# A change to a kernel

A Trainium2 kernel in Tile. Each change is traced through the code before it is run; then its result is given, and at the end why.

## The inputs

From the reference program:

~~~python
D_MODEL = 2048
BATCH = 1
SEQ = 512
DEPTH = 1
D_MIX = D_MODEL
ATTN_WIDTH = D_MIX // 2
CONV_WIDTH = D_MIX - ATTN_WIDTH
HEAD_DIM = 128
N_ATTN_HEADS = ATTN_WIDTH // HEAD_DIM
CONV_KERNEL = 31
Q_BLOCK = 128
RMS_EPS = 1e-6
LN_EPS = 1e-5
IN_SPLITS = [ATTN_WIDTH, 2 * ATTN_WIDTH, 3 * ATTN_WIDTH, 4 * ATTN_WIDTH,
             4 * ATTN_WIDTH + CONV_WIDTH, 4 * ATTN_WIDTH + 2 * CONV_WIDTH]
D_IN = 4 * ATTN_WIDTH + 3 * CONV_WIDTH
kernel_name = "hybrid_stickbreak_conformer_layer"
_drawn_inputs = setup_inputs
def setup_inputs(seed: int = 0) -> dict:
    key = jax.random.key(seed)
    ks = jax.random.split(key, 11)
    x = jax.random.normal(ks[0], (BATCH, SEQ, D_MODEL), jnp.float32)
    g_pre = 1.0 + 0.02 * jax.random.normal(ks[1], (D_MODEL,), jnp.float32)
    w_in = jax.random.normal(ks[2], (D_MODEL, D_IN), jnp.float32) * D_MODEL ** -0.5
    conv_w = jax.random.normal(ks[3], (CONV_KERNEL, 1, CONV_WIDTH), jnp.float32) * CONV_KERNEL ** -0.5
    conv_b = 0.02 * jax.random.normal(ks[4], (CONV_WIDTH,), jnp.float32)
    ln_g = 1.0 + 0.02 * jax.random.normal(ks[5], (CONV_WIDTH,), jnp.float32)
    ln_b = 0.02 * jax.random.normal(ks[6], (CONV_WIDTH,), jnp.float32)
    w_pw2 = jax.random.normal(ks[7], (CONV_WIDTH, CONV_WIDTH), jnp.float32) * CONV_WIDTH ** -0.5
    b_pw2 = 0.02 * jax.random.normal(ks[8], (CONV_WIDTH,), jnp.float32)
    w_out = jax.random.normal(ks[9], (D_MIX, D_MODEL), jnp.float32) * D_MIX ** -0.5
    g_post = 1.0 + 0.02 * jax.random.normal(ks[10], (D_MODEL,), jnp.float32)
    return {"x": x, "g_pre": g_pre, "w_in": w_in, "conv_w": conv_w, "conv_b": conv_b,
            "ln_g": ln_g, "ln_b": ln_b, "w_pw2": w_pw2, "b_pw2": b_pw2,
            "w_out": w_out, "g_post": g_post}
def setup_inputs(seed=0):
    import zlib
    import numpy as np
    out = dict(_drawn_inputs(seed))
    spreads = {}
    factors = {'conv_b': 2.804, 'ln_g': 4.752, 'ln_b': 5.604, 'b_pw2': 3.722, 'g_post': 4.055}
    for name, (base, spread) in spreads.items():
        noise = np.random.default_rng([zlib.crc32(name.encode()), seed]).standard_normal(out[name].shape)
        drawn = base * np.exp(spread * noise) if base else spread * noise
        out[name] = __import__('jax').numpy.asarray(drawn.astype(out[name].dtype))
    for name, factor in factors.items():
        out[name] = (out[name] * factor).astype(out[name].dtype)
    return out
~~~

## The kernel

This version passes the check below.

~~~python
import math
from collections import deque
from contextlib import ExitStack, nullcontext
from functools import partial
import concourse.bass as bass
import concourse.tile as tile
from concourse import mybir
from concourse._compat import with_exitstack
from concourse.masks import make_identity
F32 = mybir.dt.float32
F32R = mybir.dt.float32r
AF = mybir.ActivationFunctionType
ALU = mybir.AluOpType
P = 128
S = 512
D = 2048
KT = D // P
NT = S // P
WID = 1024
CT = WID // P
NH = 8
TAPS = 31
RMS_EPS = 1e-6
LN_EPS = 1e-5
QK_SCALE = 1.0 / math.sqrt(128.0)
LN_EXP = "natural_log_exp_and_others"
C_Q, C_K, C_V, C_ZA, C_U, C_G, C_ZC = (i * WID for i in range(7))
Z_OFF = {3: 0, 2: 512, 0: 896, 1: 1024}
A_OFF = {0: 0, 1: 512, 3: 896, 2: 1024}
ZW = 1280
SOFTMAX_TICKS, SPLIT_TICKS = 4, 2
LATER = 300
SUMS_FROM = 8
@with_exitstack
def hybrid_layer(
    ctx: ExitStack,
    tc: tile.TileContext,
    x: bass.AP,
    g_pre: bass.AP,
    w_in: bass.AP,
    conv_w: bass.AP,
    conv_b: bass.AP,
    ln_g: bass.AP,
    ln_b: bass.AP,
    w_pw2: bass.AP,
    b_pw2: bass.AP,
    w_out: bass.AP,
    g_post: bass.AP,
    out: bass.AP,
):
    nc = tc.nc
    xf = x.flatten_outer_dims()
    of = out.flatten_outer_dims()
    const = ctx.enter_context(tc.tile_pool(name="const", bufs=1))
    act8 = ctx.enter_context(tc.tile_pool(name="act8", bufs=8))
    raws = ctx.enter_context(tc.tile_pool(name="raws", bufs=2))
    his = ctx.enter_context(tc.tile_pool(name="his", bufs=2))
    los = ctx.enter_context(tc.tile_pool(name="los", bufs=2))
    t2p = ctx.enter_context(tc.tile_pool(name="t2p", bufs=32))
    small = ctx.enter_context(tc.tile_pool(name="small", bufs=4))
    dram = ctx.enter_context(tc.tile_pool(name="dram", bufs=1, space=bass.MemoryType.DRAM))
    mmp = ctx.enter_context(tc.tile_pool(name="mmp", bufs=4, space=bass.MemoryType.PSUM))
    start = ExitStack()
    trp = start.enter_context(tc.tile_pool(name="trp", bufs=4, space=bass.MemoryType.PSUM))
    early = start.enter_context(tc.tile_pool(name="early", bufs=1))
    att = ExitStack()
    def t2(name, dt=F32):
        return t2p.tile([P, S], dt, tag="t2", name=name)
    def late(name, dt=F32):
        return late_pool.tile([P, S], dt, tag="late", name=name)
    def mm(name):
        return mmp.tile([P, S], F32, tag="mm", name=name)
    def f32(ap):
        return ap.bitcast(F32)
    def split(hi, lo, src, scale=None):
        if scale is None:
            nc.scalar.activation(hi, src, AF.Copy)
            nc.vector.tensor_tensor(out=lo, in0=src, in1=f32(hi), op=ALU.subtract)
        else:
            nc.scalar.activation(hi, src, AF.Copy, scale=scale)
            nc.vector.scalar_tensor_tensor(
                out=lo, in0=src, scalar=scale, in1=f32(hi), op0=ALU.mult, op1=ALU.subtract
            )
    def rsqrt_table(y, v):
        nc.scalar.activation(y, v, AF.Ln)
        nc.scalar.activation(y, y, AF.Exp, scale=-0.5)
    def rsqrt_step(y, v, t):
        if v.shape[1] == 1:
            nc.vector.scalar_tensor_tensor(
                out=t, in0=y, scalar=v, in1=y, op0=ALU.mult, op1=ALU.mult
            )
        else:
            nc.vector.tensor_tensor(out=t, in0=y, in1=y, op=ALU.mult)
            nc.vector.tensor_tensor(out=t, in0=t, in1=v, op=ALU.mult)
        nc.vector.tensor_scalar(out=t, in0=t, scalar1=-0.5, scalar2=1.5, op0=ALU.mult, op1=ALU.add)
        nc.vector.tensor_tensor(out=y, in0=y, in1=t, op=ALU.mult)
    def rsqrt(y, v, t):
        rsqrt_table(y, v)
        rsqrt_step(y, v, t)
    nc.scalar.preload_act_table_set(LN_EXP)
    ident = const.tile([P, P], F32, name="ident")
    make_identity(nc, ident)
    pick = const.tile([4, 4, P], F32R, name="pick")
    for j in range(4):
        nc.gpsimd.tensor_copy(pick[:, j, :], ident[:4, j : j + 1].to_broadcast([4, P]))
    mean_f = const.tile([P, 1], F32, name="mean_f")
    nc.gpsimd.memset(mean_f, 1.0 / WID)
    mean_w = const.tile([P, P], F32R, name="mean_w")
    nc.gpsimd.tensor_copy(mean_w, mean_f.to_broadcast([P, P]))
    xts = []
    def load_x(m):
        tiles = [t2(f"x{m}_{j}") for j in range(4)]
        for j in range(4):
            nc.sync.dma_start(tiles[j], xf[m * P : (m + 1) * P, j * S : (j + 1) * S])
        xts.append(tiles)
    h_hi = [act8.tile([P, 4, S], F32R, tag="act", name=f"h_hi{j}") for j in range(4)]
    h_lo = [act8.tile([P, 4, S], F32R, tag="act", name=f"h_lo{j}") for j in range(4)]
    g_rows = early.tile([4, S], F32, name="g_rows")
    nc.sync.dma_start(g_rows, g_pre.rearrange("(j c) -> j c", j=4))
    load_x(0)
    g_bc = []
    def broadcast_g():
        g_hi, g_lo = (
            early.tile([4, S], F32R, name=f"g_{part}") for part in ("hi", "lo")
        )
        split(g_hi, g_lo, g_rows)
        copies = []
        for j in range(4):
            g_bc.append(t2(f"g_bc{j}"))
            ps = trp.tile([P, S], F32, tag="tr", name=f"g_ps{j}")
            nc.tensor.matmul(ps, pick[:, j, :], g_hi, start=True, stop=False)
            nc.tensor.matmul(ps, pick[:, j, :], g_lo, start=False, stop=True)
            copies.append(lambda j=j, ps=ps: nc.vector.tensor_copy(g_bc[j], ps))
        return copies
    NV = TAPS + 4
    V_CB, V_LG, V_LB, V_PB = TAPS, TAPS + 1, TAPS + 2, TAPS + 3
    vec = const.tile([P, CT, NV], F32, name="vec")
    rows = early.tile([NV, WID], F32, name="rows")
    def load_vectors():
        nc.sync.dma_start(rows[0:TAPS, :], conv_w.rearrange("k o c -> (k o) c"))
        for i, src in ((V_CB, conv_b), (V_LG, ln_g), (V_LB, ln_b), (V_PB, b_pw2)):
            nc.sync.dma_start(rows[i : i + 1, :], src[None, :])
    def turn_vectors():
        ps = trp.tile([P, S], F32, tag="tr", name="vec_ps")
        for c in range(CT):
            nc.tensor.transpose(
                ps[:, c * NV : (c + 1) * NV], rows[:, c * P : (c + 1) * P], ident[:NV, :NV],
            )
        nc.vector.tensor_copy(
            vec, ps[:, : CT * NV].rearrange("p (c v) -> p c v", v=NV)
        )
    sums = [small.tile([P, 4], F32, tag="ss", name=f"ss{m}") for m in range(NT)]
    def square(m, j):
        junk = early.tile([P, S], F32, tag="junk", bufs=2, name=f"junk{m}_{j}")
        nc.scalar.activation(junk, xts[m][j], AF.Square, accum_out=sums[m][:, j : j + 1])
    roots = {}
    def root_table(m):
        v = small.tile([P, 1], F32, tag="v", name=f"v{m}")
        y = small.tile([P, 1], F32, tag="y", name=f"y{m}")
        nc.vector.reduce_sum(out=v, in_=sums[m], axis=mybir.AxisListType.X)
        nc.vector.tensor_scalar(
            out=v, in0=v, scalar1=1.0 / D, scalar2=RMS_EPS, op0=ALU.mult, op1=ALU.add
        )
        rsqrt_table(y, v)
        roots[m] = y, v
    def root(m):
        y, v = roots[m]
        rsqrt_step(y, v, small.tile([P, 1], F32, tag="t", name=f"t{m}"))
        return y
    def scale_x(m, j, y):
        xt = xts[m][j]
        nc.vector.scalar_tensor_tensor(
            out=xt, in0=xt, scalar=y, in1=g_bc[j], op0=ALU.mult, op1=ALU.mult
        )
    def turn_x(m, j):
        ps = trp.tile([P, S], F32, tag="tr", name=f"xT{m}_{j}")
        for i in range(4):
            cs = slice(i * P, (i + 1) * P)
            nc.tensor.transpose(ps[:, cs], xts[m][j][:, cs], ident)
        src = ps.rearrange("p (i t) -> p i t", i=4)
        ms = slice(m * P, (m + 1) * P)
        hi, lo = h_hi[j][:, :, ms], h_lo[j][:, :, ms]
        nc.scalar.activation(hi, src, AF.Copy)
        return lambda: nc.vector.tensor_tensor(out=lo, in0=src, in1=f32(hi), op=ALU.subtract)
    floor = [0]
    def stream(src, kn, name, ahead=2000):
        ahead = min(ahead, tc.cur_priority - floor[0])
        with tc.high_priority(offset=ahead) if ahead > 0 else nullcontext():
            raw, hi, lo = fetch(src, kn, name)
            split(hi, lo, raw)
        return hi, lo
    def fetch(src, kn, name):
        n = src.shape[1]
        raw = raws.tile([P, kn, n], F32, tag="raw", name=f"r_{name}")
        hi = his.tile([P, kn, n], F32R, tag="hi", name=f"h_{name}")
        lo = los.tile([P, kn, n], F32R, tag="lo", name=f"l_{name}")
        nc.sync.dma_start(raw, src.rearrange("(k p) c -> p k c", p=P))
        return raw, hi, lo
    steps = []
    latest = [None]
    class Step:
        def __init__(self, load, units):
            self.load, self.units = load, units
    def mm3(ps, w, a, first, last):
        (wh, wl), (ah, al) = w, a
        nc.tensor.matmul(ps, wh, ah, start=first, stop=False)
        nc.tensor.matmul(ps, wh, al, start=False, stop=False)
        latest[0] = nc.tensor.matmul(ps, wl, ah, start=False, stop=last).ins
    def h_at(k, lo=0, hi=S):
        return h_hi[k // 4][:, k % 4, lo:hi], h_lo[k // 4][:, k % 4, lo:hi]
    def pair(c0, post, name):
        ps = {}
        def unit(half, i):
            def go(w):
                hi, lo = w
                if half == 0:
                    ps[i] = mm(f"{name}_{i}")
                cs = slice(i * P, (i + 1) * P)
                for k in range(8):
                    mm3(
                        ps[i], (hi[:, k, cs], lo[:, k, cs]), h_at(half * 8 + k),
                        half == 0 and k == 0, half == 1 and k == 7,
                    )
                if half == 1:
                    post(i, ps[i])
            return go
        for half in range(2):
            src = w_in[half * 1024 : (half + 1) * 1024, c0 : c0 + 256]
            steps.append(Step(
                lambda src=src, half=half: stream(src, 8, f"{name}{half}"),
                [unit(half, 0), unit(half, 1)],
            ))
    bgq = deque()
    sig, conv = {}, {}
    def post_g(c):
        def post(i, ps):
            sig[c + i] = t2(f"sig{c + i}")
            nc.scalar.activation(sig[c + i], ps, AF.Sigmoid)
        return post
    def post_u(c):
        def post(i, ps):
            ct = c + i
            hg = hgp.tile([P, TAPS - 1 + S], F32, tag="hg", name=f"hg{ct}")
            nc.gpsimd.memset(hg[:, : TAPS - 1], 0.0)
            nc.vector.tensor_tensor(out=hg[:, TAPS - 1 :], in0=ps, in1=sig.pop(ct), op=ALU.mult)
            acc = t2(f"acc{ct}")
            conv[ct] = acc
            bgq.append(lambda: nc.vector.tensor_scalar(
                out=acc, in0=hg[:, 0:S], scalar1=vec[:, ct, 0:1],
                scalar2=vec[:, ct, V_CB : V_CB + 1], op0=ALU.mult, op1=ALU.add,
            ))
            for j in range(1, TAPS):
                bgq.append(lambda j=j: nc.vector.scalar_tensor_tensor(
                    out=acc, in0=hg[:, j : j + S], scalar=vec[:, ct, j : j + 1], in1=acc,
                    op0=ALU.mult, op1=ALU.add,
                ))
            bgq.append(lambda: add_to_sum(ct))
        return post
    s_hi, s_lo = {}, {}
    ln_sums = {}
    def add_to_sum(c):
        if c == 1:
            ln_sums[0] = t2("ln_sum")
            nc.gpsimd.tensor_tensor(out=ln_sums[0], in0=conv[0], in1=conv[1], op=ALU.add)
        elif c > 1:
            nc.gpsimd.tensor_tensor(out=ln_sums[0], in0=ln_sums[0], in1=conv[c], op=ALU.add)
    def mean_of(src, name):
        hi, lo = late(f"{name}_hi", F32R), late(f"{name}_lo", F32R)
        split(hi, lo, src)
        ps = op2.tile([P, S], F32, tag="o2", name=f"ln_{name}")
        nc.tensor.matmul(ps, mean_w, hi, start=True, stop=False)
        nc.tensor.matmul(ps, mean_w, lo, start=False, stop=True)
        return ps
    def layer_norm():
        mu = mean_of(ln_sums[0], "mu")
        yield
        sqs = [late(f"ln_sq{c}") for c in range(CT)]
        for c in range(CT):
            nc.vector.tensor_tensor(out=conv[c], in0=conv[c], in1=mu, op=ALU.subtract)
            nc.scalar.activation(sqs[c], conv[c], AF.Square)
            if c >= 2:
                eng = nc.gpsimd if c % 2 == 0 else nc.vector
                eng.tensor_tensor(out=sqs[c % 2], in0=sqs[c % 2], in1=sqs[c], op=ALU.add)
            yield
        nc.vector.tensor_tensor(out=sqs[0], in0=sqs[0], in1=sqs[1], op=ALU.add)
        var = mean_of(sqs[0], "var")
        v, y, t = late("ln_v"), late("ln_y"), late("ln_t")
        nc.vector.tensor_scalar_add(v, var, LN_EPS)
        tc.keep_in_program_order(nc.scalar.preload_act_table_set(LN_EXP))
        rsqrt(y, v, t)
        yield
        for c in range(CT):
            nc.vector.tensor_tensor(out=conv[c], in0=conv[c], in1=y, op=ALU.mult)
            nc.scalar.activation(
                conv[c], conv[c], AF.Silu, scale=vec[:, c, V_LG : V_LG + 1],
                bias=vec[:, c, V_LB : V_LB + 1],
            )
            yield
        for c in range(CT):
            s_hi[c], s_lo[c] = late(f"s_hi{c}", F32R), t2(f"s_lo{c}", F32R)
            split(s_hi[c], s_lo[c], conv[c])
            yield
    v_hi, v_lo, q_parts, k_parts, o_raw = {}, {}, {}, {}, {}
    heads_ready, ticks = deque(), [0]
    def v_src(chunk, kg):
        return w_in[kg * S : (kg + 1) * S, C_V + chunk * S : C_V + (chunk + 1) * S]
    def v_load(chunk, kg):
        return stream(v_src(chunk, kg), 4, f"v{chunk}{kg}")
    def v_block(chunk, kg, m, ps, w):
        hi, lo = w
        for i in range(4):
            k = kg * 4 + i
            ah, al = h_at(k, m * P, (m + 1) * P)
            first, last = k == 0, k == KT - 1
            nc.tensor.matmul(ps, ah, hi[:, i, :], start=first, stop=False)
            nc.tensor.matmul(ps, ah, lo[:, i, :], start=False, stop=False)
            nc.tensor.matmul(ps, al, hi[:, i, :], start=False, stop=last)
        if kg == 3:
            a, b = t2(f"v_hi{chunk}_{m}", F32R), t2(f"v_lo{chunk}_{m}", F32R)
            v_hi[chunk, m], v_lo[chunk, m] = a, b
            split(a, b, ps)
    def values(chunk):
        ps = {}
        def unit(kg, ms):
            def go(w):
                for m in ms:
                    if kg == 0:
                        ps[m] = mm(f"v{chunk}_{m}")
                    v_block(chunk, kg, m, ps[m], w)
            return go
        for kg in range(4):
            steps.append(Step(
                lambda kg=kg: v_load(chunk, kg), [unit(kg, (0, 1)), unit(kg, (2, 3))]
            ))
    def post_q(h):
        def post(i, ps):
            a, b = t2(f"q_hi{h + i}", F32R), t2(f"q_lo{h + i}", F32R)
            q_parts[h + i] = a, b
            split(a, b, ps, scale=QK_SCALE)
        return post
    def post_k(h):
        def post(i, ps):
            a, b = t2(f"k_hi{h + i}", F32R), t2(f"k_lo{h + i}", F32R)
            k_parts[h + i] = a, b
            split(a, b, ps)
            heads_ready.append((h + i, ticks[0] + 2))
        return post
    def keep_past(t):
        for b in range(NT):
            o = Z_OFF[b] + b * P
            blk = t[:, o : o + P]
            nc.gpsimd.affine_select(
                out=blk, in_=blk, compare_op=ALU.is_gt, fill=0.0, base=0,
                pattern=[[-1, P]], channel_multiplier=1,
            )
    def attend(h):
        (qh, ql), (kh, kl) = q_parts.pop(h), k_parts.pop(h)
        chunk, hs = h // 4, slice((h % 4) * P, (h % 4 + 1) * P)
        z = zp.tile([P, 3 * S], F32, tag="z", name=f"z{h}")
        for b in (3, 2, 0, 1):
            w = (b + 1) * P
            ts = slice(b * P, (b + 1) * P)
            mm3(z[:, Z_OFF[b] : Z_OFF[b] + w], (qh[:, ts], ql[:, ts]), (kh[:, :w], kl[:, :w]),
                True, True)
        t1 = attp.tile([P, ZW], F32, tag="t1", name=f"t1_{h}")
        t3 = attp.tile([P, ZW], F32, tag="t3", name=f"t3_{h}")
        zz = z[:, :ZW]
        tc.keep_in_program_order(nc.scalar.preload_act_table_set(LN_EXP))
        nc.scalar.activation(t1, zz, AF.Abs)
        nc.scalar.activation(t1, t1, AF.Exp, scale=-1.0)
        nc.scalar.activation(t1, t1, AF.Ln, bias=1.0)
        nc.vector.scalar_tensor_tensor(
            out=t1, in0=zz, scalar=0.0, in1=t1, op0=ALU.max, op1=ALU.add
        )
        keep_past(t1)
        for b in range(NT):
            sl = slice(Z_OFF[b], Z_OFF[b] + (b + 1) * P)
            src = t1[:, sl][:, ::-1]
            nc.vector.tensor_tensor_scan(
                out=t3[:, sl][:, ::-1], data0=src, data1=src, initial=0.0,
                op0=ALU.add, op1=ALU.bypass,
            )
        nc.vector.tensor_tensor(out=t3, in0=zz, in1=t3, op=ALU.subtract)
        nc.scalar.activation(t3, t3, AF.Exp)
        keep_past(t3)
        yield
        aps = zp.tile([P, 3 * S], F32, tag="z", name=f"aT{h}")
        for sb in range(NT):
            for b in range(sb, NT):
                o = A_OFF[sb] + (b - sb) * P
                i = Z_OFF[b] + sb * P
                nc.tensor.transpose(aps[:, o : o + P], t3[:, i : i + P], ident)
        ah = attp.tile([P, ZW], F32R, tag="ah", name=f"ah{h}")
        al = attp.tile([P, ZW], F32R, tag="al", name=f"al{h}")
        split(ah, al, aps[:, :ZW])
        yield
        o_ps = op.tile([P, S], F32, tag="o", name=f"o_ps{h}")
        for sb in range(NT):
            w = (NT - sb) * P
            asl = slice(A_OFF[sb], A_OFF[sb] + w)
            mm3(o_ps[:, sb * P :], (v_hi[chunk, sb][:, hs], v_lo[chunk, sb][:, hs]),
                (ah[:, asl], al[:, asl]), sb == 0, sb == NT - 1)
        o_raw[h] = t2(f"o{h}")
        nc.scalar.copy(o_raw[h], o_ps)
        yield
    def attention():
        while True:
            while not heads_ready or ticks[0] < heads_ready[0][1]:
                yield
            h = heads_ready.popleft()[0]
            stages = attend(h)
            for wait in (SOFTMAX_TICKS, SPLIT_TICKS, 0):
                next(stages)
                for _ in range(wait):
                    yield
    def post_za(h):
        def post(i, ps):
            sz = t2(f"sz{h + i}")
            nc.scalar.activation(sz, ps, AF.Silu)
            o = o_raw[h + i]
            nc.gpsimd.tensor_tensor(out=o, in0=o, in1=sz, op=ALU.mult)
        return post
    szc = {}
    def post_zc(c):
        def post(i, ps):
            szc[c + i] = t2(f"szc{c + i}")
            nc.scalar.activation(szc[c + i], ps, AF.Silu)
        return post
    def pointwise(t):
        def unit(i):
            def go(w):
                hi, lo = w
                c = 2 * t + i
                ps = mm(f"pw{c}")
                cs = slice(i * P, (i + 1) * P)
                for k in range(CT):
                    mm3(ps, (hi[:, k, cs], lo[:, k, cs]), (s_hi[k], s_lo[k]), k == 0, k == CT - 1)
                yc = szc[c]
                nc.vector.scalar_tensor_tensor(
                    out=yc, in0=ps, scalar=vec[:, c, V_PB : V_PB + 1], in1=yc,
                    op0=ALU.add, op1=ALU.mult,
                )
            return go
        src = w_pw2[:, t * 256 : (t + 1) * 256]
        steps.append(Step(lambda: stream(src, 8, f"pw{t}"), [unit(0), unit(1)]))
    HT = S // 2
    form = {}
    partial_form = []
    def y_raw(k, half):
        t = o_raw[k] if k < CT else szc[k - CT]
        return t[:, half * HT : (half + 1) * HT]
    def make_form(q):
        hi = act8.tile([P, CT, HT], F32R, tag="act", name=f"f_hi{q}")
        lo = act8.tile([P, CT, HT], F32R, tag="act", name=f"f_lo{q}")
        form[q] = hi, lo
        tt = nc.vector.tensor_tensor
        plain = {1: (0, 0), 2: (CT, 0), 4: (CT, 1)}
        if q in plain:
            k0, half = plain[q]
            for k in range(CT):
                split(hi[:, k], lo[:, k], y_raw(k0 + k, half))
            return
        if q in (5, 7):
            partial_form[:] = [
                t2(f"form{q}_{j}").rearrange("p (i t) -> p i t", i=2) for j in range(4)
            ]
        for k in range(CT):
            f = partial_form[k // 2][:, k % 2]
            if q == 5:
                tt(out=f, in0=y_raw(k, 1), in1=y_raw(CT + k, 1), op=ALU.subtract)
            elif q == 6:
                tt(out=f, in0=f, in1=y_raw(k, 0), op=ALU.subtract)
            elif q == 3:
                tt(out=f, in0=f, in1=y_raw(CT + k, 0), op=ALU.add)
            else:
                tt(out=f, in0=y_raw(k, 0), in1=y_raw(k, 1), op=ALU.subtract)
            if k % 2:
                j = k // 2
                split(hi[:, k - 1 : k + 1], lo[:, k - 1 : k + 1], partial_form[j])
    yg, xr, gp = {}, {}, {}
    ssy = const.tile([P, NT, 4], F32, name="ssy")
    def load_final():
        for e in range(4):
            gp[e] = fin.tile([P, S], F32, tag="gp", bufs=4, name=f"gp{e}")
            nc.sync.dma_start(gp[e], g_post[e * S : (e + 1) * S].partition_broadcast(P))
    def load_residual(m):
        xr[m] = act8.tile([P, 4, S], F32, tag="act", name=f"xr{m}")
        nc.sync.dma_start(xr[m], xf[m * P : (m + 1) * P, :].rearrange("t (e c) -> t e c", e=4))
    SUMS = ((5, (0, 0), (0, 1)), (6, 5, (1, 1)), (4, 6, (1, 0)), (7, (0, 1), (1, 1)))
    PLAIN = {1: (0, 0), 3: (1, 1), 2: (1, 0)}
    ORDER = (1, 5, 6, 3, 2, 7, 4)
    w_sum = {}
    sumq = deque()
    def w_block(r, c, p, kg):
        rows = slice((r * 2 + kg) * S, (r * 2 + kg + 1) * S)
        cols = slice((2 * p + c) * S, (2 * p + c + 1) * S)
        return w_out[rows, cols].rearrange("(k p) c -> p k c", p=P)
    def plan_sums():
        for q, base, more in SUMS:
            for accumulate in (False, True):
                for p in range(2):
                    for kg in range(2):
                        def go(q=q, base=base, more=more, accumulate=accumulate, p=p, kg=kg):
                            if accumulate:
                                return nc.gpsimd.dma_start(
                                    w_sum[q, p, kg], w_block(*more, p, kg), accum_op=ALU.add
                                )
                            w_sum[q, p, kg] = dram.tile([P, 4, S], F32, name=f"ws{q}{p}{kg}")
                            return nc.gpsimd.dma_start(
                                w_sum[q, p, kg],
                                w_sum[base, p, kg] if isinstance(base, int)
                                else w_block(*base, p, kg),
                            )
                        sumq.append(go)
    plan_sums()
    turn = [0]
    def parts(name):
        turn[0] += 1
        if turn[0] % 3 == 0:
            return (
                fin.tile([P, 4, S], F32R, tag="hi", bufs=1, name=f"h_{name}"),
                fin.tile([P, 4, S], F32R, tag="lo", bufs=1, name=f"l_{name}"),
            )
        return (
            his.tile([P, 4, S], F32R, tag="hi", name=f"h_{name}"),
            los.tile([P, 4, S], F32R, tag="lo", name=f"l_{name}"),
        )
    def load_w(q, p, kg):
        name = f"w{q}{p}{kg}"
        n = ORDER.index(q)
        if (p, kg) == (1, 0) and n + 1 < len(ORDER):
            make_form(ORDER[n + 1])
        ahead = min(2000, tc.cur_priority - floor[0])
        with tc.high_priority(offset=ahead):
            raw = raws.tile([P, 4, S], F32, tag="raw", name=f"r_{name}")
            nc.sync.dma_start(raw, w_block(*PLAIN[q], p, kg) if q in PLAIN else w_sum[q, p, kg])
            hi, lo = parts(name)
            split(hi, lo, raw)
        return hi, lo
    banks = {}
    def keep(tag, m, e, name):
        yg[m, e] = t2(f"{name}{m}_{e}")
        return yg[m, e]
    def square_sum(m, e, src):
        junk = fin.tile([P, S], F32, tag="junk", bufs=1, name=f"jy{m}_{e}")
        nc.scalar.activation(junk, src, AF.Square, accum_out=ssy[:, m, e : e + 1])
    def product_done(q, p, i):
        m1, m2 = i, 2 + i
        a, b = banks.get(("a", p, i)), banks.get(("b", p, i))
        tt = nc.vector.tensor_tensor
        if q == 1:
            nc.scalar.copy(keep("s1", m1, 2 * p, "s1_"), a)
        elif q == 5:
            nc.scalar.copy(keep("t5", m2, 2 * p + 1, "t5_"), b)
        elif q == 6:
            nc.scalar.copy(keep("r", m1, 2 * p + 1, "r_"), a)
        elif q == 3:
            c12 = yg[m1, 2 * p + 1]
            tt(out=c12, in0=b, in1=c12, op=ALU.subtract)
            done(m1, 2 * p + 1)
        elif q == 2:
            c11 = yg[m1, 2 * p]
            tt(out=c11, in0=banks["c", p, i], in1=c11, op=ALU.add)
            done(m1, 2 * p)
        elif q == 7:
            c22 = yg[m2, 2 * p + 1]
            tt(out=c22, in0=c22, in1=a, op=ALU.subtract)
            done(m2, 2 * p + 1)
        else:
            e = 2 * p
            c21 = keep("c21", m2, e, "c21_")
            square_sum(m2, e, a)
            scaled = partial(nc.vector.tensor_tensor, out=c21, in0=a, in1=gp[e], op=ALU.mult)
            if p == 0:
                scaled()
                sum_most(m2)
                finish(m1, 2, lambda: None)
            else:
                with tc.manual_schedule(engines={mybir.EngineType.DVE}):
                    finish(m2, 2, scaled)
            return
        if q == 2 and p == 1:
            sum_most(m1)
    def done(m, e):
        square_sum(m, e, yg[m, e])
        nc.vector.tensor_tensor(out=yg[m, e], in0=yg[m, e], in1=gp[e], op=ALU.mult)
    def bank(q, p, i):
        which = {1: "a", 6: "a", 7: "a", 4: "a", 5: "b", 3: "b", 2: "c"}[q]
        if q in (1, 2, 5):
            pool, tag = (mmp, "mm") if q == 1 else (op2, "o2")
            banks[which, p, i] = pool.tile([P, S], F32, tag=tag, name=f"{which}{p}{i}")
        return banks[which, p, i]
    def product(q):
        first, last = q in (1, 2, 5), q in (4, 2, 3)
        def run(w, p, kg, i):
            if kg == 0:
                bank(q, p, i)
            ps = bank_of(q, p, i)
            hi, lo = w
            fh, fl = form[q]
            for k in range(4):
                kk = kg * 4 + k
                ts = slice(i * P, (i + 1) * P)
                st, en = first and kk == 0, kk == CT - 1
                nc.tensor.matmul(ps, fh[:, kk, ts], hi[:, k, :], start=st, stop=False, skip_group_check=True)
                nc.tensor.matmul(ps, fh[:, kk, ts], lo[:, k, :], start=False, stop=False, skip_group_check=True)
                nc.tensor.matmul(ps, fl[:, kk, ts], hi[:, k, :], start=False, stop=en, skip_group_check=True)
            if kg == 1:
                product_done(q, p, i)
            elif q == ORDER[0] and (p, i) == (0, 0):
                tc.keep_in_program_order(nc.scalar.preload_act_table_set(LN_EXP))
        def bank_of(q, p, i):
            which = {1: "a", 6: "a", 7: "a", 4: "a", 5: "b", 3: "b", 2: "c"}[q]
            return banks[which, p, i]
        held = []
        for p in range(2):
            for kg in range(2):
                if q == 4 and p == 1:
                    if kg == 0:
                        units = [lambda w: held.append(w)]
                    else:
                        def half(i):
                            def go(w):
                                run(held[0], 1, 0, i)
                                run(w, 1, 1, i)
                            return go
                        units = [half(0), half(1)]
                else:
                    units = [
                        lambda w, p=p, kg=kg, i=i: run(w, p, kg, i) for i in range(2)
                    ]
                if q == 4 and (p, kg) in ((0, 0), (0, 1)):
                    rest = units[1]
                    units[1] = lambda w, rest=rest, kg=kg: (rest(w), load_residual(2 * kg), load_residual(2 * kg + 1))
                steps.append(Step(lambda q=q, p=p, kg=kg: load_w(q, p, kg), units))
    most = {}
    def sum_most(m):
        v = const.tile([P, 1], F32, name=f"fv{m}")
        nc.vector.tensor_tensor(out=v, in0=ssy[:, m, 0:1], in1=ssy[:, m, 1:2], op=ALU.add)
        nc.vector.tensor_tensor(out=v, in0=v, in1=ssy[:, m, 3:4], op=ALU.add)
        nc.vector.tensor_scalar(
            out=v, in0=v, scalar1=1.0 / D, scalar2=RMS_EPS, op0=ALU.mult, op1=ALU.add
        )
        most[m] = v
    def finish(m, left, scaled):
        v = most[m]
        y = small.tile([P, 1], F32, tag="y", name=f"fy{m}")
        t = small.tile([P, 1], F32, tag="t", name=f"ft{m}")
        nc.vector.scalar_tensor_tensor(
            out=v, in0=ssy[:, m, left : left + 1], scalar=1.0 / D, in1=v, op0=ALU.mult, op1=ALU.add
        )
        scaled()
        rsqrt(y, v, t)
        for e in range(4):
            o = xr[m][:, e, :]
            if e == 1 or e == 3 and m < 3:
                nc.scalar.mul(yg[m, e], yg[m, e], y)
                nc.gpsimd.tensor_tensor(out=o, in0=yg[m, e], in1=o, op=ALU.add)
            else:
                nc.vector.scalar_tensor_tensor(
                    out=o, in0=yg[m, e], scalar=y, in1=o, op0=ALU.mult, op1=ALU.add
                )
            nc.sync.dma_start(of[m * P : (m + 1) * P, e * S : (e + 1) * S], o)
    def heads(t):
        pair(C_Q + t * 256, post_q(2 * t), f"q{t}")
        pair(C_K + t * 256, post_k(2 * t), f"k{t}")
    def gates_a(t):
        pair(C_ZA + t * 256, post_za(2 * t), f"za{t}")
    def gates_c(t):
        pair(C_ZC + t * 256, post_zc(2 * t), f"zc{t}")
    def conv_in(t):
        pair(C_G + t * 256, post_g(2 * t), f"g{t}")
        pair(C_U + t * 256, post_u(2 * t), f"u{t}")
    conv_in(0)
    heads(0)
    conv_in(1)
    heads(1)
    values(1)
    conv_in(2)
    heads(2)
    conv_in(3)
    heads(3)
    gates_a(0)
    gates_a(1)
    gates_c(0)
    gates_a(2)
    n_norm = len(steps)
    gates_c(1)
    gates_c(2)
    gates_c(3)
    gates_a(3)
    n_in = len(steps)
    for t in range(4):
        pointwise(t)
    n_pw = len(steps)
    for q in ORDER:
        product(q)
    ctx.enter_context(tc.manual_schedule(engines={mybir.EngineType.PE}))
    ps0 = [mm(f"v0_{m}") for m in range(NT)]
    with tc.manual_schedule(engines={mybir.EngineType.DVE, mybir.EngineType.Activation}):
        copies = broadcast_g()
        w0 = [fetch(v_src(0, 0), 4, "v00")]
        load_x(1)
        w0.append(fetch(v_src(0, 1), 4, "v01"))
        load_x(2)
        load_x(3)
        load_vectors()
        floor[0] = tc.cur_priority
        def part(kg, i):
            raw, hi, lo = w0[kg]
            split(hi[:, i], lo[:, i], raw[:, i])
        def x_tile(m, y, *between):
            scale_x(m, 0, y)
            scale_x(m, 1, y)
            for j in range(4):
                for f in between:
                    f(j)
                lo = turn_x(m, j)
                if j + 2 < 4:
                    scale_x(m, j + 2, y)
                lo()
        def go(kg, m):
            v_block(0, kg, m, ps0[m], w0[kg][1:])
        def ahead(m):
            def at(j):
                if j < 2:
                    square(m, 2 * j)
                    square(m, 2 * j + 1)
                elif j == 2:
                    root_table(m)
                else:
                    root(m)
            return at
        for j in range(4):
            square(0, j)
        for c in copies[:3]:
            c()
        root_table(0)
        x_tile(0, root(0), lambda j: part(0, j), lambda j: copies[3]() if j == 0 else None)
        go(0, 0)
        for j in range(4):
            part(1, j)
            square(1, j)
        root_table(1)
        go(1, 0)
        root(1)
        for m in range(1, NT):
            between = [ahead(m + 1)] if m + 1 < NT else []
            x_tile(m, roots[m][0], *between, lambda j: go(0, m) if j == 3 else None)
            go(1, m)
    raw, *w = fetch(v_src(0, 2), 4, "v02")
    for i in range(4):
        split(w[0][:, i], w[1][:, i], raw[:, i])
    for kg in (2, 3):
        if kg == 3:
            w = v_load(0, kg)
        for m in range(NT):
            v_block(0, kg, m, ps0[m], w)
    turn_vectors()
    start.close()
    zp = att.enter_context(tc.tile_pool(name="zp", bufs=1, space=bass.MemoryType.PSUM))
    op = att.enter_context(tc.tile_pool(name="op", bufs=1, space=bass.MemoryType.PSUM))
    attp = att.enter_context(tc.tile_pool(name="attp", bufs=1))
    hgp = att.enter_context(tc.tile_pool(name="hgp", bufs=2))
    heads_run = attention()
    def background(count, later):
        for _ in range(count):
            if bgq:
                tc.cur_priority += later
                bgq.popleft()()
                tc.cur_priority -= later
    loaded = {0: steps[0].load()}
    for n, step in enumerate(steps):
        if n == n_norm:
            att.close()
            op2 = ctx.enter_context(
                tc.tile_pool(name="op2", bufs=4, space=bass.MemoryType.PSUM)
            )
            late_stack = ExitStack()
            late_pool = late_stack.enter_context(tc.tile_pool(name="late", bufs=11))
            ln = layer_norm()
            bgq.extend([lambda: next(ln, None)] * (3 * CT + 3))
        if n == n_pw - 1:
            make_form(ORDER[0])
        if n == n_pw:
            late_stack.close()
            fin = ctx.enter_context(tc.tile_pool(name="fin", bufs=1))
            load_final()
        if n >= SUMS_FROM and sumq:
            tc.add_manual_dep(
                sumq.popleft()().ins, latest[0].name,
                mybir.DependencyInfo(mybir.DependencyClass.Sync, mybir.DependencyReason.DATA),
                reason="not before its step",
            )
        if n + 1 < len(steps):
            loaded[n + 1] = steps[n + 1].load()
        w = loaded.pop(n)
        for unit in step.units:
            unit(w)
            if n < n_norm:
                ticks[0] += 1
                next(heads_run)
                background(4, LATER)
            else:
                background(2, 0)
_INS = ["x", "g_pre", "w_in", "conv_w", "conv_b", "ln_g", "ln_b", "w_pw2", "b_pw2", "w_out", "g_post"]
_OUTS = [((1, 512, 2048), "float32")]
def kernel(**inputs):
    import numpy as _np
    import concourse.bacc as _bacc
    import concourse.tile as _tile
    from concourse import mybir as _mybir
    from concourse.bass_utils import run_bass_kernel_spmd as _run
    nc = _bacc.Bacc("TRN2", target_bir_lowering=False, num_devices=1)
    arrays, args = {}, []
    for name in _INS:
        a = _np.ascontiguousarray(inputs[name])
        arrays[f"in_{name}_dram"] = a
        args.append(nc.dram_tensor(f"in_{name}_dram", a.shape, _mybir.dt.from_np(a.dtype), kind="ExternalInput").ap())
    for i, (shape, dtype) in enumerate(_OUTS):
        dt = _mybir.dt.from_np(_np.dtype(dtype))
        args.append(nc.dram_tensor(f"out_{i}_dram", shape, dt, kind="ExternalOutput").ap())
    with _tile.TileContext(nc) as tc:
        hybrid_layer(tc, *args)
    r = _run(nc, [arrays], core_ids=[0])
    got = tuple(r.results[0][f"out_{i}_dram"] for i in range(len(_OUTS)))
    return got[0]
~~~

## The check

Each version is built for the chip and then run in the instruction-level simulator with its race detector on. The run must end, and the outputs must be finite and agree with the reference within bounds. A version can fail by a data race, a semaphore race, a deadlock, NaN or inf, wrong values, a read of memory that it has not written, or a refusal by the build. The simulator fills memory that was never written with NaN and refuses most reads of bytes that still belong to an earlier tile. Tile gives a tile its slot at its first write; tiles of one tag take their slots in the order in which the code first writes them, while other ready work may be reordered; a deadlock over slots is found when the kernel is built. The race detector takes semaphore waits and drains, with what follows from them, as order. Queue order serves between TensorE's matmuls and transposes, except in the row-tile case below; on another engine it does not order a compute instruction's write after an earlier compute instruction's read, whatever the distance. It also counts as data races, when nothing orders them, two engines on one PSUM bank and 32-partition quadrant, reads included; two matmuls from different row tiles of one tiling mode into one bank and quadrant; and two Pool instructions in which different Q7 cores both read or both write the same 16 partitions, the cores being counted from each operand's start partition. A wait on an engine's compute instruction covers its earlier compute instructions. Most reads of SBUF or PSUM bytes last written under another tensor's name are refused, padding included.

## Change 1, to the kernel above

~~~diff
--- before.py
+++ after.py
@@ -100,38 +100,21 @@
     nc.scalar.preload_act_table_set(LN_EXP)
     ident = const.tile([P, P], F32, name="ident")
     make_identity(nc, ident)
-    pick = const.tile([4, 4, P], F32R, name="pick")
-    for j in range(4):
-        nc.gpsimd.tensor_copy(pick[:, j, :], ident[:4, j : j + 1].to_broadcast([4, P]))
     mean_f = const.tile([P, 1], F32, name="mean_f")
     nc.gpsimd.memset(mean_f, 1.0 / WID)
     mean_w = const.tile([P, P], F32R, name="mean_w")
     nc.gpsimd.tensor_copy(mean_w, mean_f.to_broadcast([P, P]))
-    xts = []
-    def load_x(m):
-        tiles = [t2(f"x{m}_{j}") for j in range(4)]
-        for j in range(4):
-            nc.sync.dma_start(tiles[j], xf[m * P : (m + 1) * P, j * S : (j + 1) * S])
-        xts.append(tiles)
+    xts = [[t2(f"x{m}_{j}") for j in range(4)] for m in range(NT)]
+    def load_x(m, j):
+        nc.sync.dma_start(xts[m][j], xf[m * P : (m + 1) * P, j * S : (j + 1) * S])
     h_hi = [act8.tile([P, 4, S], F32R, tag="act", name=f"h_hi{j}") for j in range(4)]
     h_lo = [act8.tile([P, 4, S], F32R, tag="act", name=f"h_lo{j}") for j in range(4)]
-    g_rows = early.tile([4, S], F32, name="g_rows")
-    nc.sync.dma_start(g_rows, g_pre.rearrange("(j c) -> j c", j=4))
-    load_x(0)
-    g_bc = []
-    def broadcast_g():
-        g_hi, g_lo = (
-            early.tile([4, S], F32R, name=f"g_{part}") for part in ("hi", "lo")
-        )
-        split(g_hi, g_lo, g_rows)
-        copies = []
-        for j in range(4):
-            g_bc.append(t2(f"g_bc{j}"))
-            ps = trp.tile([P, S], F32, tag="tr", name=f"g_ps{j}")
-            nc.tensor.matmul(ps, pick[:, j, :], g_hi, start=True, stop=False)
-            nc.tensor.matmul(ps, pick[:, j, :], g_lo, start=False, stop=True)
-            copies.append(lambda j=j, ps=ps: nc.vector.tensor_copy(g_bc[j], ps))
-        return copies
+    g_rows = early.tile([KT, P], F32, name="g_rows")
+    g_col = const.tile([P, KT], F32, name="g_col")
+    def turn_g():
+        ps = trp.tile([P, S], F32, tag="tr", name="g_ps")
+        nc.tensor.transpose(ps[:, :KT], g_rows, ident[:KT, :KT])
+        nc.vector.tensor_copy(g_col, ps[:, :KT])
     NV = TAPS + 4
     V_CB, V_LG, V_LB, V_PB = TAPS, TAPS + 1, TAPS + 2, TAPS + 3
     vec = const.tile([P, CT, NV], F32, name="vec")
@@ -150,9 +133,16 @@
             vec, ps[:, : CT * NV].rearrange("p (c v) -> p c v", v=NV)
         )
     sums = [small.tile([P, 4], F32, tag="ss", name=f"ss{m}") for m in range(NT)]
-    def square(m, j):
-        junk = early.tile([P, S], F32, tag="junk", bufs=2, name=f"junk{m}_{j}")
-        nc.scalar.activation(junk, xts[m][j], AF.Square, accum_out=sums[m][:, j : j + 1])
+    def square(m, j, eng=None):
+        junk = t2(f"junk{m}_{j}")
+        total = sums[m][:, j : j + 1]
+        if eng is None:
+            nc.scalar.activation(junk, xts[m][j], AF.Square, accum_out=total)
+        else:
+            eng.tensor_tensor_reduce(
+                out=junk, in0=xts[m][j], in1=xts[m][j], scale=1.0, scalar=0.0,
+                op0=ALU.mult, op1=ALU.add, accum_out=total,
+            )
     roots = {}
     def root_table(m):
         v = small.tile([P, 1], F32, tag="v", name=f"v{m}")
@@ -167,21 +157,37 @@
         y, v = roots[m]
         rsqrt_step(y, v, small.tile([P, 1], F32, tag="t", name=f"t{m}"))
         return y
-    def scale_x(m, j, y):
-        xt = xts[m][j]
-        nc.vector.scalar_tensor_tensor(
-            out=xt, in0=xt, scalar=y, in1=g_bc[j], op0=ALU.mult, op1=ALU.mult
-        )
+    whole = {}
     def turn_x(m, j):
         ps = trp.tile([P, S], F32, tag="tr", name=f"xT{m}_{j}")
         for i in range(4):
             cs = slice(i * P, (i + 1) * P)
             nc.tensor.transpose(ps[:, cs], xts[m][j][:, cs], ident)
+        if m == 0:
+            whole[j] = early.tile([P, 4, S], F32, tag="whole", bufs=3, name=f"xw{j}")
         src = ps.rearrange("p (i t) -> p i t", i=4)
         ms = slice(m * P, (m + 1) * P)
         hi, lo = h_hi[j][:, :, ms], h_lo[j][:, :, ms]
         nc.scalar.activation(hi, src, AF.Copy)
-        return lambda: nc.vector.tensor_tensor(out=lo, in0=src, in1=f32(hi), op=ALU.subtract)
+        return (
+            lambda: nc.vector.tensor_tensor(out=lo, in0=src, in1=f32(hi), op=ALU.subtract),
+            lambda: nc.scalar.copy(whole[j][:, :, ms], src),
+        )
+    rbc = []
+    def broadcast_roots():
+        ps = trp.tile([P, S], F32, tag="tr", name="r_ps")
+        for m in range(NT):
+            wide = t2(f"rw{m}")[:, :P]
+            nc.vector.tensor_copy(wide, roots[m][0].to_broadcast([P, P]))
+            nc.tensor.transpose(ps[:, m * P : (m + 1) * P], wide, ident)
+        rbc.append(t2("rbc"))
+        nc.scalar.copy(rbc[0], ps)
+    def norm(k):
+        x = whole[k // 4][:, k % 4, :]
+        nc.vector.scalar_tensor_tensor(
+            out=x, in0=x, scalar=g_col[:, k : k + 1], in1=rbc[0], op0=ALU.mult, op1=ALU.mult
+        )
+        split(h_hi[k // 4][:, k % 4, :], h_lo[k // 4][:, k % 4, :], x)
     floor = [0]
     def stream(src, kn, name, ahead=2000):
         ahead = min(ahead, tc.cur_priority - floor[0])
@@ -318,7 +324,7 @@
         if kg == 3:
             a, b = t2(f"v_hi{chunk}_{m}", F32R), t2(f"v_lo{chunk}_{m}", F32R)
             v_hi[chunk, m], v_lo[chunk, m] = a, b
-            split(a, b, ps)
+            split(a, b, ps, scale=roots[m][0] if chunk == 0 else None)
     def values(chunk):
         ps = {}
         def unit(kg, ms):
@@ -698,64 +704,78 @@
     ctx.enter_context(tc.manual_schedule(engines={mybir.EngineType.PE}))
     ps0 = [mm(f"v0_{m}") for m in range(NT)]
     with tc.manual_schedule(engines={mybir.EngineType.DVE, mybir.EngineType.Activation}):
-        copies = broadcast_g()
-        w0 = [fetch(v_src(0, 0), 4, "v00")]
-        load_x(1)
-        w0.append(fetch(v_src(0, 1), 4, "v01"))
-        load_x(2)
-        load_x(3)
-        load_vectors()
-        floor[0] = tc.cur_priority
+        w0 = {}
+        def load_w0(kg, eng=nc.sync):
+            raw, hi, lo = (
+                raws.tile([P, 4, S], F32, tag="raw", name=f"r_v0{kg}"),
+                his.tile([P, 4, S], F32R, tag="hi", name=f"h_v0{kg}"),
+                los.tile([P, 4, S], F32R, tag="lo", name=f"l_v0{kg}"),
+            )
+            w0[kg] = raw, hi, lo
+            if kg == 0:
+                for i in range(4):
+                    eng.dma_start(raw[:, i], v_src(0, 0)[i * P : (i + 1) * P, :])
+            else:
+                eng.dma_start(raw, v_src(0, kg).rearrange("(k p) c -> p k c", p=P))
         def part(kg, i):
             raw, hi, lo = w0[kg]
-            split(hi[:, i], lo[:, i], raw[:, i])
-        def x_tile(m, y, *between):
-            scale_x(m, 0, y)
-            scale_x(m, 1, y)
-            for j in range(4):
-                for f in between:
-                    f(j)
-                lo = turn_x(m, j)
-                if j + 2 < 4:
-                    scale_x(m, j + 2, y)
-                lo()
-        def go(kg, m):
+            k = kg * 4 + i
+            split(hi[:, i], lo[:, i], raw[:, i], g_col[:, k : k + 1])
+        nc.sync.dma_start(g_rows, g_pre.rearrange("(k p) -> k p", p=P))
+        load_x(0, 0)
+        load_w0(0, nc.scalar)
+        for m in range(1, NT):
+            load_x(m, 0)
+        for m in range(NT):
+            load_x(m, 1)
+        load_w0(1)
+        for m in range(NT):
+            load_x(m, 2)
+        for m in range(NT):
+            load_x(m, 3)
+        floor[0] = tc.cur_priority
+        turn_g()
+        blocks = [(kg, m) for kg in range(4) for m in range(NT)]
+        squares = {}
+        for n, (j, m) in enumerate((j, m) for j in range(4) for m in range(NT)):
+            squares.setdefault(n * 3 // 8, []).append((m, j, nc.vector if n % 2 else None))
+        def turn_block(n):
+            if n < len(blocks):
+                kg, m = blocks[n]
+                return turn_x(m, kg)
+            return ()
+        for f in turn_block(0):
+            f()
+        for i in range(4):
+            part(0, i)
+        for f in turn_block(1):
+            f()
+        normed = 0
+        for n, (kg, m) in enumerate(blocks):
+            rest = turn_block(n + 2)
             v_block(0, kg, m, ps0[m], w0[kg][1:])
-        def ahead(m):
-            def at(j):
-                if j < 2:
-                    square(m, 2 * j)
-                    square(m, 2 * j + 1)
-                elif j == 2:
-                    root_table(m)
-                else:
-                    root(m)
-            return at
-        for j in range(4):
-            square(0, j)
-        for c in copies[:3]:
-            c()
-        root_table(0)
-        x_tile(0, root(0), lambda j: part(0, j), lambda j: copies[3]() if j == 0 else None)
-        go(0, 0)
-        for j in range(4):
-            part(1, j)
-            square(1, j)
-        root_table(1)
-        go(1, 0)
-        root(1)
-        for m in range(1, NT):
-            between = [ahead(m + 1)] if m + 1 < NT else []
-            x_tile(m, roots[m][0], *between, lambda j: go(0, m) if j == 3 else None)
-            go(1, m)
-    raw, *w = fetch(v_src(0, 2), 4, "v02")
-    for i in range(4):
-        split(w[0][:, i], w[1][:, i], raw[:, i])
-    for kg in (2, 3):
-        if kg == 3:
-            w = v_load(0, kg)
-        for m in range(NT):
-            v_block(0, kg, m, ps0[m], w)
+            for f in rest:
+                f()
+            if kg < 3:
+                if m == 0 and kg > 0:
+                    load_w0(kg + 1)
+                part(kg + 1, m)
+            for sq in squares.get(n, ()):
+                square(*sq)
+            if n == 6:
+                for other in range(NT):
+                    root_table(other)
+                for other in range(NT):
+                    root(other)
+                broadcast_roots()
+            if n > 6:
+                for _ in range((0,0,0,0,0,0,0,1,1,2,1,1,1,2,2,2)[n]):
+                    norm(normed)
+                    normed += 1
+        while normed < KT:
+            norm(normed)
+            normed += 1
+    load_vectors()
     turn_vectors()
     start.close()
     zp = att.enter_context(tc.tile_pool(name="zp", bufs=1, space=bass.MemoryType.PSUM))
~~~

### Trace

1. Hunks, in order.
- `pick` is removed from `const`; `xts` becomes 16 `t2` tiles made up front; `load_x(m, j)` issues one DMA each.
- `broadcast_g` and `g_bc` are replaced by `g_rows` [16,128], `g_col` [128,16] and `turn_g`, which uses one `tr` bank.
- `square` takes its junk from tag `t2` and can run as `tensor_tensor_reduce` on VectorE.
- `scale_x` is removed. `turn_x` gains `whole[j]` (tag `whole`, 3 bufs, 8 KiB) and returns two closures.
- `broadcast_roots` and `norm(k)` are new.
- `v_block` scales the final split by `roots[m][0]` for chunk 0.
- The prologue is rewritten as 16 blocks (kg, m), with `load_w0`, `part`, squares, roots and norms. `load_vectors` moves to the end.

2. Algebra. `part` splits `raw[:, i]` times `g_col[:, k]`, where partition p of row tile k is input row k*128+p. `g_rows` is "(k p) -> k p" transposed, so `g_col[p,k]` = g[k*128+p]. V block m has tokens on its partitions, and `roots[m][0]` is [P,1] per token. The result is r·(x·(g·w)), as before. `norm` forms x·g_col·rbc. Transposing a wide tile whose row t holds r[t] everywhere gives r[t] at column t on every partition, which matches the hT layout.

3. Are new operands legal? `activation(..., AF.Copy, scale=AP)`: ScalarE takes a scale as an immediate or a [128,1] pointer, and `nc.scalar.mul(yg[m, e], yg[m, e], y)` already multiplies by such an AP. The VectorE split has PSUM `src`, an SBUF scalar and SBUF `hi`, so one PSUM tensor input. `norm` has two SBUF tensors starting at partition 0. `tensor_tensor_reduce` reads one SBUF tile twice and writes SBUF; its builder is not printed. `load_w0(0, nc.scalar)` is an ordinary HWDGE copy.

4. SBUF space comes close to the limit. act8 8*8192 = 65536; raws, his and los 6*8192 = 49152; t2p 32*2048 = 65536; together 180224. const: ident 512, mean_f 32, mean_w 512, vec 1120, ssy 64, g_col 64, four fv 128 = 2432. small: four tags of 4*32 = 512. Base 183168. early: whole 3*8192 = 24576, rows 1024*4 = 4096, g_rows 512 = 29184. The total is 212352. The limit is 224 KiB less 16 KiB, about 208 KiB, leaving about 500 bytes. The later `fin` peak is 26624, below early. It fits, narrowly; any small builder constants are not printed.

5. PSUM: mmp 4 plus trp 4 is 8 banks, unchanged. Does trp rotate? `g_ps` is freed by its VectorE copy. Blocks 0 and 1 are emptied before the loop; `turn_block(n+2)` transposes into a bank before `v_block(n)`, and its closures run right after. At n=6 `r_ps` follows xT block 8, whose closures were already issued. At most two banks are live in program order.

6. `whole` has four tiles on three slots. `whole[3]` is made in `turn_block(12)` at n=10 and first written by its `scalar.copy` after `v_block` 10. It needs `whole[0]` released, whose last users are norm 0..3. Counts from the tuple: n=7 one, n=8 one, n=9 two, so norm(3) is issued at n=9, one block earlier. ScalarE and VectorE are held in program order and norm(3) precedes on both, so no cycle forms.

7. Are norms issued before their data, or before `h_hi` is finished with? norm(0) at n=7 rewrites `h_hi[0]`; its chunk-0 readers are blocks 0..3. n=10 gives norm(4), after blocks 4..7. n=13 gives norms 7 and 8; h group 2 is read by blocks 8..11. n=15 gives 11 and 12; norm(12) touches group 3 after `v_block` 15 in that same iteration. The remaining 13..15 come in the `while`. In `whole`, group 1 is filled by turns 4..7, group 2 by turn 11 at n=9, and group 3 by turn 15 at n=13. Each comes before its norm.

8. Roots: `squares` keys are n*3//8 for 0..15, giving 0..5, so all 16 sums are issued by n=5 and `root_table` comes at n=6. Columns j of `ss` are all written. The v, y and t tags have four slots for four tiles. `roots[m][0]` is read last in blocks 12..15, after `root` updated it in place, and no new `y` tile is written until `finish`.

9. Weight slots, two each. kg 0 and 1 load first. `load_w0(2)` at n=4 takes v00's raw slot, read by parts before the loop; its `hi` slot was read by blocks 0..3, all earlier on TensorE. part(2, 0..3) runs at n=4..7, ahead of block 8. `load_w0(3)` at n=8 follows block 7; parts run at n=8..11, ahead of block 12. part(1, m) at n=0..3 precedes block 4. Every wait points backward in program order.

10. t2 has 32 slots: 16 x plus at most 16 junk, each released after its single write. The four `rw` tiles come after blocks 0..8 are turned and all squares are issued, so slots are free. v_hi and v_lo need eight while x tiles retire by n=13. The x DMAs precede the first junk in code, matching first-write order. No t2 cycle appears.

11. Race questions. The `xT` bank is read by ScalarE, VectorE, then ScalarE; removed waits went with removed readers, and Tile serialises two engines on one bank. Tile also orders the overwrite of `h_hi` by `norm` after the TensorE reads, tracked per tile access. The ps0 groups sit in separate banks, so `first_mm` in one cannot clear another; the transposes use trp banks.

12. Later readers: `conv_in(0)` and `values(1)` are traced after all norms, and their weights lack g while h holds it. `rows` is written by `load_vectors` just before `turn_vectors`. No printed name refers to `g_bc` or `pick` any more.

13. Weighing: no certain fault was found. The riskiest new access is the first write of `whole[3]` into `whole[0]`'s slot, closed by the tuple putting two norms at n=9. After it come the about 500 spare bytes and the unprinted `tensor_tensor_reduce` builder. The forecast is that the version passes.

Verdict before the run: it passes the check (chance of passing: 80 in 100).

### Result

The version passed the check.

## Why change 1 passed

A near version deadlocked:

~~~text
DeadlockException: Deadlock detected!
Tile xw3_519 (needed by I-534, InstTensorCopy from kernel.py::174) is waiting for a slot of tag 'whole' of pool 'early' (bufs=3); all of that tag's slots are held by xw0_174, xw1_251, xw2_360.
Tile r_u00_776 (needed by I-779, InstDMACopy from kernel.py::203) is waiting for a slot of tag 'raw' of pool 'raws' (bufs=2); all of that tag's slots are held by r_g01_720, r_v03_428.
Tile h_g01_721 (needed by I-724, InstActivation from kernel.py::77) is waiting for a slot of tag 'hi' of pool 'his' (bufs=2); all of that tag's slots are held by h_g00_715, h_v03_429.
[cut]
~~~

From that version to this one:

~~~diff
--- before.py
+++ after.py
@@ -739,5 +739,5 @@
         squares = {}
         for n, (j, m) in enumerate((j, m) for j in range(4) for m in range(NT)):
-            squares.setdefault(n // 2, []).append((m, j, nc.vector if n % 2 else None))
+            squares.setdefault(n * 3 // 8, []).append((m, j, nc.vector if n % 2 else None))
         def turn_block(n):
             if n < len(blocks):
@@ -763,5 +763,5 @@
             for sq in squares.get(n, ()):
                 square(*sq)
-            if n == 8:
+            if n == 6:
                 for other in range(NT):
                     root_table(other)
@@ -769,6 +769,6 @@
                     root(other)
                 broadcast_roots()
-            if n > 8:
-                for _ in range(1 + (n >= 13)):
+            if n > 6:
+                for _ in range((0,0,0,0,0,0,0,1,1,2,1,1,1,2,2,2)[n]):
                     norm(normed)
                     normed += 1
~~~

The tightest place is tag `whole`: four tiles on `bufs=3`. `whole[3]` is first written by the closure `nc.scalar.copy(whole[j][:, :, ms], src)` of `turn_block(12)`, issued at n=10. It needs the slot of `whole[0]`, whose last users are in `norm(3)`. The manual schedule holds ScalarE and VectorE in program order, so `norm(3)` must be issued earlier.

The passing tuple gives counts 1, 1, 2 at n=7, 8, 9: norms 0, 1, then 2 and 3. The gate `if n > 6` needs `rbc` by n=6, hence `if n == 6`, and all squares before it. `n * 3 // 8` ends at 15*3//8 = 5.

The near version issued one norm each at n=9, 10, 11, 12, so `norm(3)` came at n=12, behind the n=10 copy in ScalarE order. The copy waited for a slot that only later instructions on its own queue could free. The message says this: `xw3_519`, needed by I-534, waits while `xw0_174`, `xw1_251` and `xw2_360` hold the slots. The `raw` and `hi` waits are likely consequences. The deciding rule is slot reuse plus program order, from the code and the message.

The trace in hindsight. The forecast was right. Step 6 decided it: it found four tiles on three slots and placed norm(3) at n=9 before the copy at n=10. Recounting gives the same numbers. Step 8 covers the matching gate, with squares ending at n=5 before the roots at n=6.

Step 7's norm indices, step 9's load and part positions, and step 4's sum (212352 bytes, about 500 spare) recount correctly.

Step 3 rested on the unprinted `tensor_tensor_reduce` builder, and step 4 on 32-byte padding and unseen builder constants. The pass settles that this build accepts both; it does not settle the exact spare bytes or behaviour on a chip, not run.

To carry over. When a tag has fewer slots than tiles and its engines are held in program order, find the iteration of the reusing tile's first write and check that the last uses that free a slot for it do not wait behind that write, on its own queue or through what depends on it. Moving those uses earlier also requires checking that their inputs, here the squares and roots, move ahead too.
